# Two-layer conditioned transformer trunk with attention, Hyena mixing and mixture of experts

A Trainium2 kernel in Tile, and a series of changes to it. Each change is traced through the code, then its result is given.

The kernel runs two layers, each with a mixer of latent attention, a Hyena long convolution done by DFT matmuls and gated branches; a dense feed-forward stage ends the first layer and a routed mixture of eight experts the second. Most matmuls use F32R high and low parts in three products (`mm3`), with weights streamed from HBM and split on chip. Large activations live in 17 numbered SBUF slots that a Python list `free` hands out first in, first out, each slot being a tag with one buffer; PSUM is handed out as eight bank tags. The first `moe_pass` serves up to 128 tokens per expert, and a second pass inside `tc.If(big > 128)` serves the overflow before a final norm writes the output. The framework derives semaphores from the traced accesses, and a tile gets its slot at its first write, on a tag with one buffer only after the earlier tile of that tag is released.

## The inputs

The reference program's inputs, by name, type and shape:

~~~text
x: float32 [1, 256, 1024]
c: float32 [1, 1024]
ctx: float32 [1, 256, 1024]
c_ctx: float32 [1024]
w_mod: float32 [2, 1024, 6144]
b_mod: float32 [2, 6144]
norm1_g: float32 [2, 1024]
norm2_g: float32 [2, 1024]
w_in: float32 [2, 1024, 4256]
q_norm_g: float32 [2, 384]
kv_norm_g: float32 [2, 256]
w_uq: float32 [2, 384, 768]
w_uk: float32 [2, 256, 512]
w_uv: float32 [2, 256, 512]
hy_short_w: float32 [2, 3, 1536]
hy_short_b: float32 [2, 1536]
hy_w1: float32 [2, 17, 64]
hy_b1: float32 [2, 64]
hy_w2: float32 [2, 64, 64]
hy_b2: float32 [2, 64]
hy_w3: float32 [2, 64, 1024]
hy_freq: float32 [2, 64]
hy_decay: float32 [2, 2, 512]
hy_bias: float32 [2, 512]
w_br_attn: float32 [2, 512, 1024]
w_br_hy: float32 [2, 512, 1024]
w_out: float32 [2, 1024, 1024]
ffn_w_gate: float32 [1, 1024, 2816]
ffn_w_up: float32 [1, 1024, 2816]
ffn_w_down: float32 [1, 2816, 1024]
moe_router: float32 [1, 1024, 8]
moe_w_gate: float32 [1, 8, 1024, 2816]
moe_w_up: float32 [1, 8, 1024, 2816]
moe_w_down: float32 [1, 8, 2816, 1024]
final_g: float32 [1024]
~~~

## The kernel

This version passes the check below. Parts that the changes do not touch are left out, as marked.

~~~python
import math
from contextlib import ExitStack
import numpy as np
import concourse.bass as bass
import concourse.tile as tile
from concourse import mybir
F32 = mybir.dt.float32
F32R = mybir.dt.float32r
I32 = mybir.dt.int32
BF16 = mybir.dt.bfloat16
AF = mybir.ActivationFunctionType
OP = mybir.AluOpType
AX = mybir.AxisListType.X
D = 1024
DFF = 2816
NE = 8
EPS = 1e-6
SCALE = 96 ** -0.5
KV0, HY0, GT0 = 384, 672, 2208
MAGIC = 12582912.0
TWO_PI = 2.0 * math.pi
C1 = 6.28125
C2 = float(np.float32(np.int64((TWO_PI - C1) * 2 ** 21) / 2.0 ** 21))
C3 = TWO_PI - C1 - C2
PI_LO = 3.1415925
N_SLOT = 17
AHEAD = 2, 3
V_N1, V_N2, V_QN, V_KN, V_SB, V_HB, V_F1, V_F2, V_FR, V_SW, V_BM, V_COLS = 0, 8, 16, 19, 21, 33, 37, 38, 39, 40, 76, 124
def shape_constants():
# ... lines 30 to 36 left out
    col = np.tile(np.arange(64, dtype=np.float32), 4)
# ... lines 38 to 53 left out
    rev = np.broadcast_to(np.tile(8 - np.arange(8), 2), (128, 16))
# ... lines 55 to 58 left out
    def __init__(self, h, l, slot=None):
        self.h, self.l, self.slot = h, l, slot
class Stream:
    def __init__(self, nc, specs, raws, bufs, gone=None, raw_gone=None):
        self.nc, self.specs, self.raws, self.bufs, self.gone, self.raw_gone = nc, specs, raws, list(bufs), gone, raw_gone
        self.made, self.used, self.dead, self.ready, self.retired, self.fetched = 0, 0, 0, {}, [], []
# ... lines 65 to 91 left out
    def take(self, key, held=0):
        i = self.used
        self.used += 1
        assert self.specs[i][0] == key, (self.specs[i][0], key)
        while self.dead < i - held:
            buf = self.ready.pop(self.dead)[0]
            self.dead += 1
            if buf in self.retired:
                self.retired.remove(buf)
                self.gone(buf)
            else:
                self.bufs.append(buf)
        while self.made < len(self.specs) and self.bufs:
            self.make()
        return self.ready[i][1:]
    def retire(self, buf):
        if buf in self.bufs:
            self.bufs.remove(buf)
            self.gone(buf)
        else:
            self.retired.append(buf)
def trunk(ctx, tc, T, out, dump=None, stop=None):
    nc = tc.nc
    dump = dump or (lambda *a: None)
    consts = ctx.enter_context(tc.tile_pool(name="consts", bufs=1))
    slots = ctx.enter_context(tc.tile_pool(name="slots", bufs=1))
    small = ctx.enter_context(tc.tile_pool(name="small", bufs=1))
    psum = ctx.enter_context(tc.tile_pool(name="psum", bufs=1, space=bass.MemoryType.PSUM))
    act, dve, pool, pe = nc.scalar, nc.vector, nc.gpsimd, nc.tensor
    uid = [0]
    def nm(s):
        uid[0] += 1
        return f"{s}_{uid[0]}"
    banks, held = list(range(8)), set()
    def PS(hold=None):
        k = next(b for b in banks if b not in held)
        banks.remove(k)
        banks.append(k)
        if hold is not None:
            held.add(k)
            hold.append(k)
        return psum.tile([128, 512], F32, name=nm("ps"), tag=f"bank{k}")
    def release(hold):
        held.difference_update(hold)
        for k in hold:
            banks.remove(k)
            banks.append(k)
        hold.clear()
    free = list(range(N_SLOT))
    class Slot:
        def __init__(self, k, t):
            self.k, self.t = k, t
    def slot(dtype, shape=None, name="s"):
        k = free.pop(0)
        t = slots.tile([128] + list(shape or [2048]), dtype, name=nm(name), tag=f"slot{k}")
        return Slot(k, t)
    def drop(*ss):
        for s in ss:
            free.append(s.k)
    def tmp(tag, shape, dtype=F32, bufs=2):
        return small.tile([128] + list(shape), dtype, name=nm(tag), tag=tag, bufs=bufs)
    def f(ap):
        return ap.bitcast(F32)
    def mm(o, l, r, a, b):
        pe.matmul(o, l, r, start=a, stop=b)
    def mm3(o, lh, ll, rh, rl, a, b):
        pe.matmul(o, lh, rh, start=a, stop=False)
        pe.matmul(o, lh, rl, start=False, stop=False)
        pe.matmul(o, ll, rh, start=False, stop=b)
    def copy(i, o, src):
        if i % 2:
            dve.tensor_copy(o, src)
        else:
            act.activation(o, src, AF.Copy)
    def split(*parts):
        for h, _, src in parts:
            act.activation(h, src, AF.Copy)
        for h, l, src in parts:
            dve.tensor_tensor(l, src, f(h), OP.subtract)
    def row_bcast(t, off, n):
        return bass.AP(tensor=t.tensor, offset=t.offset + off, ap=[[0, 128], [1, n]])
    def wap(w, r0, nk, c0, ncol):
        return w[r0:r0 + nk * 128, c0:c0 + ncol].rearrange("(k p) c -> p k c", p=128)
    misc = consts.tile([128, 288], F32, name="misc")[:, 0:274]
# ... lines 176 to 178 left out
    ones_r = consts.tile([128, 128], F32R, name="ones_r")
# ... lines 180 to 183 left out
    ones_b = consts.tile([128, 1], BF16, name="ones_b")
    dve.tensor_copy(ones_b, t[:, 0:1])
    mhalf = consts.tile([128, 4], F32, name="mhalf")
    dve.memset(mhalf, -0.5)
    condT = consts.tile([128, 8, 2], F32, name="condT")
    vecs = consts.tile([128, 2, V_COLS], F32, name="vecs")
    modA = {}
    invS = [consts.tile([128, 4], F32, name=f"invS{l}") for l in range(2)]
# ... lines 192 to 229 left out
    def vcol(l, a, n=1):
        return vecs[:, l, a:a + n]
    consts.tile([128, 24], F32, name="fill")
    raw_t = consts.tile([128, 4, 1024], F32, name="raw")
    hl_t = [consts.tile([128, 2, 1024], F32R, name=f"hl{i}") for i in range(3)]
    ri = [0]
    def raw_next():
        ri[0] += 1
        return raw_t[:, (ri[0] - 1) % 4, :]
# ... lines 239 to 254 left out
        def hy(c):
            specs.append((("hy", l, c), 1024, [(0, 1024, wap(w, 0, 8, HY0 + c * 128, 128), 8)], None))
        def qk(p):
            specs.append((("qk", l, p), 1024,
                          [(0, 576, wap(T["w_uq"][l], 0, 3, p * 192, 192), 3),
                           (576, 832, wap(T["w_uk"][l], 0, 2, p * 128, 128), 2)], qk_parts))
# ... lines 261 to 295 left out
        def back():
            for buf in bufs:
                ws.retire(buf)
        return back
    def set_mod(key, sc, sh):
        neg = consts.tile([128, 8], F32, name="neg_%d_%d_%d" % key)
        dve.tensor_scalar(neg, sh, -1.0, None, OP.mult)
        modA[key] = (sc, sh, neg)
    def mod_first(loads, norms, done):
# ... lines 305 to 309 left out
        sel = consts.tile([128, 2, 2], F32, name="sel")
# ... lines 311 to 314 left out
        cols = [[consts.tile([128, 8], F32, name=f"{n}_0_{c}") for n in ("sc1", "sh1", "neg1")] for c in range(2)]
# ... lines 316 to 376 left out
        def last():
            finish(acc[0])
            drop(acc[0])
        last.defer = True
        return steps + [last]
    def defer(fn):
        fn.defer = True
        bg.insert(0, fn)
    def fin_feature(l, kind, ncond, dst, then=None):
        def go(acc):
            parts = []
            for c in range(ncond):
# ... lines 389 to 406 left out
    bc = {}
    def fin_bcast(l, kind, ncond, key, half=0):
        def go(acc):
            if key not in bc:
                bc[key] = slot(F32, [2, 1024], "bc")
# ... lines 412 to 439 left out
    def run_bg_to(*key):
        while key not in done:
            bg.pop(0)()
    def flush_bg():
        while bg:
            bg.pop(0)()
    def mod_cols(l, kind, ncond):
        return [consts.tile([128, 8], F32, name=f"mod{kind}_{l}_{c}") for c in range(ncond)]
    def queue_norm_mods(l, which, ncond):
# ... lines 449 to 451 left out
        def then():
            for c in range(ncond):
                dve.scalar_tensor_tensor(sc[c], sc[c], 1.0, vcol(l, vrow, 8), OP.add, OP.mult)
                set_mod((which, l, c), sc[c], sh[c])
        bg.extend(mod_task(l, ksc, ncond, fin_feature(l, ksc, ncond, lambda c: sc[c], then)))
    def rstd_of(ss, n, width):
        dve.tensor_scalar(ss, ss, 1.0 / width, EPS, OP.mult, OP.add)
        pool.tensor_tensor(ss, ss, mhalf[:, 0:n], OP.pow)
    class Norm:
        def __init__(self, src, b0, parts):
            self.src, self.c0, self.parts = src, b0 * 128, parts
            self.sq = tmp("sq", [2, 4], bufs=3)
            self.ss = tmp("ss", [4], bufs=4)
            self.xn = self.nT = None
        def squares(self, i, k):
            n = D // self.parts
            junk = tmp("P", [512], bufs=6)
            act.activation(junk[:, :n], self.src[:, i, k * n:(k + 1) * n], AF.Square, accum_out=self.sq[:, i, k:k + 1])
        def rstd(self, i):
            v = self.ss[:, i:i + 1]
            dve.tensor_reduce(v, self.sq[:, i, 0:self.parts], axis=AX, op=OP.add)
            rstd_of(v, 1, D)
        def scale(self, i):
            if self.xn is None:
                self.xn = slot(F32, [2, 1024], "xn")
            self.rstd(i)
            dve.tensor_scalar(self.xn.t[:, i, :], self.src[:, i, :], self.ss[:, i:i + 1], None, OP.mult)
        def transpose(self, q):
            p = PS()
            p3 = p.rearrange("p (j t) -> p j t", j=2)
            for j in range(2):
                c = (q * 2 + j) * 128
                for i in range(2):
                    pe.transpose(p3[:, j, i * 128:(i + 1) * 128], self.xn.t[:, i, c:c + 128], ident)
            if q == 3:
                drop(self.xn)
            return p3
        def keep(self):
            ps = [self.transpose(q) for q in range(4)]
            self.nT = slot(F32, [8, 256], "nT")
            for q in range(4):
                copy(q, self.nT.t[:, 2 * q:2 * q + 2, :], ps[q])
        def evac(self, q, src, ab, hTh, hTl):
            t = tmp("t2", [2, 256], bufs=3)
            part = [[x[q // 2].t[:, q % 2 * 2 + j, self.c0:self.c0 + 256] for x in (hTh, hTl)] for j in range(2)]
# ... lines 497 to 505 left out
            dve.scalar_tensor_tensor(part[1][1], src[:, 1, :], a1, t[:, 1, :], OP.mult, OP.subtract)
        def finish(self, ab, hTh, hTl):
            ps = [self.transpose(q) for q in range(4)]
            for q in range(4):
                self.evac(q, ps[q], ab, hTh, hTl)
    def hT_views(hTh, hTl):
        return (lambda kc: hTh[kc // 4].t[:, kc % 4, :]), (lambda kc: hTl[kc // 4].t[:, kc % 4, :])
    def load_dft(name, q=pool, now=True):
        raw = slot(F32, [2, 512], "dft")
        q.dma_start(out=raw.t, in_=T[name].rearrange("(k p) c -> p k c", p=128))
        return split_dft(raw) if now else raw
    def split_dft(raw):
        s = slot(F32R, [2, 2, 512], "dfts")
        split((s.t[:, 0], s.t[:, 1], raw.t))
        drop(raw)
        return s
    def filter_steps(l, state, q):
        P = {}
# ... lines 524 to 546 left out
        def s1():
            w = P["w"].t
            p = PS()
            mm(p[0:64, 0:256], w[0:17, 0:64], w[0:17, 128:384], True, True)
            sine(p, V_F1, w[0:64, 384:640])
        def s2():
# ... lines 553 to 557 left out
            E = P["E"] = slot(F32, [2, 1024], "E")
# ... lines 559 to 588 left out
        def s5():
# ... lines 590 to 595 left out
            K = slot(F32, [2, 2, 512], "K")
            hs, ls = P["AB"]
            F = P["F"].t
# ... lines 599 to 618 left out
    def mixer(l, hTh, hTl, state, hooks, fsteps, in_q=None):
        N = 512 if l == 0 else 256
        NS = N // 256
        H, L = hT_views(hTh, hTl)
# ... lines 623 to 654 left out
        def to_T(toks, nb, nk, gain, dst):
            for kc in range(nk):
                p = PS()
                for tb in range(nb):
                    pe.transpose(p[:, tb * 128:(tb + 1) * 128], toks[tb][:, kc * 128:(kc + 1) * 128], ident)
                h, lo = dst(kc)
                g = vcol(l, gain + kc)
                act.activation(h, p[:, :nb * 128], AF.Copy, scale=g)
                dve.scalar_tensor_tensor(lo, p[:, :nb * 128], g, f(h), OP.mult, OP.subtract)
# ... lines 664 to 691 left out
        if l == 0:
            z = slot(F32, [4, 512], "z")
            zv = z.t
        else:
            z = qtab
            zv = z.t[:, 2:4].rearrange("p a (b t) -> p (a b) t", b=2)
        x0 = []
        vbuf = {}
        def proj_block(key, n):
            wh, wl = (t.rearrange("p (k c) -> p k c", k=8) for t in ws.take(key))
            p = PS()
            for kc in range(8):
                mm3(p[:, :n], wh[:, kc], wl[:, kc], H(kc)[:, :n], L(kc)[:, :n], kc == 0, kc == 7)
            return p
        def short_conv(p, c, u):
            p3 = p[:, :N].rearrange("p (s t) -> p s t", s=NS)
            u3 = u.rearrange("p (s t) -> p s t", s=NS)
            for k in (0, 2):
                act.activation(pads[k // 2][:, :NS, 1:257], p3, AF.Copy, scale=vcol(l, V_SW + 12 * k + c))
            act.activation(u, p[:, :N], AF.Identity, bias=vcol(l, V_SB + c), scale=vcol(l, V_SW + 12 + c))
            for k in (0, 2):
                pool.tensor_tensor(u3, u3, pads[k // 2][:, :NS, k:k + 256], OP.add)
        def unit(c):
# ... lines 715 to 720 left out
            if c < 4:
                vbuf[c] = u
            else:
                pool.tensor_tensor(zv[:, c - 4, :N], vbuf.pop(c - 4)[:, :N], u[:, :N], OP.mult)
        units = [0, 4, 1, 5, 2, 6, 3, 7, 8, 9, 10, 11]
        def next_unit():
            if units:
                unit(units.pop(0))
        next_unit()
        if l == 1:
            kv_T()
        if fsteps:
            fsteps.pop(0)()
        next_unit()
        if fsteps:
            fsteps.pop(0)()
        K = state["K"]
        cq = Pair(N, "cq")
        to_T(cq_tok, N // 128, 3, V_QN, lambda kc: (cq.h[:, kc, :], cq.l[:, kc, :]))
        vt = slot(F32, [4, 512], "vt")
        wh, wl = (t.rearrange("p (k c) -> p k c", k=2) for t in ws.take(("uv", l)))
        for kb in range(4):
            p = PS()
            for kc in range(2):
                mm3(p, ckv.t[:, 0, kc, kb * 128:(kb + 1) * 128], ckv.t[:, 1, kc, kb * 128:(kb + 1) * 128],
                    wh[:, kc], wl[:, kc], kc == 0, kc == 1)
            copy(kb, vt.t[:, kb, :], p)
        qt = slot(F32R, [2, 2, 512], "qt")
        pt = slot(F32, [2, 4, 256], "pt")
        oT = Pair(N, "oT")
        def qpart(pr):
            c = pr % 2 * 256 if l else 0
            return qt.t[:, :, :, c:c + N]
        def proj_pair(pr):
            wh, wl = ws.take(("qk", l, pr))
            k, q = kt[pr % len(kt)], qpart(pr)
            wqh, wql = (t[:, 0:768].rearrange("p (k e c) -> p k e c", k=3, e=2) for t in (wh, wl))
            wkh, wkl = (t[:, 768:1024].rearrange("p (k c) -> p k c", k=2) for t in (wh, wl))
            p = PS()
            for kc in range(2):
                mm3(p, wkh[:, kc], wkl[:, kc], ckv.t[:, 0, kc, :], ckv.t[:, 1, kc, :], kc == 0, kc == 1)
            split(*[(k.t[r, e, 0, :], k.t[r, e, 1, :], p[r, :]) for e, r in ((0, slice(0, 64)), (1, slice(64, 128)))])
            parts = []
            for e in range(2):
                p = PS()
                for kc in range(3):
                    mm3(p[:, :N], wqh[:, kc, e], wql[:, kc, e], cq.h[:, kc, :], cq.l[:, kc, :], kc == 0, kc == 2)
                t = tmp("t2", [512], bufs=3)
                dve.tensor_tensor(t[:, :N], p[:, :N], qtab.t[:, e, :N], OP.mult)
                parts.append((q[:, e, 0], q[:, e, 1], t[:, :N]))
            split(*parts)
        prob = {}
        def scores(h):
            e = h % 2
            q, k = qpart(h // 2), kt[h // 2 % len(kt)].t
            qh, ql, kh, kl = q[:, e, 0], q[:, e, 1], k[:, e, 0], k[:, e, 1]
            st = tmp("st", [3, 4], bufs=3)
            groups = [(PS(), slice(0, 512), [0]), (PS(), slice(0, 512), [1])]
            if l == 0:
                groups.append((PS(), slice(256, 512), [2, 3]))
            for p, ks, blks in groups:
                n = 512 // len(blks)
                for i, b in enumerate(blks):
                    mm3(p[:, i * n:(i + 1) * n], qh[:, b * 128:(b + 1) * 128], ql[:, b * 128:(b + 1) * 128],
                        kh[:, ks], kl[:, ks], True, True)
                b0, nb = blks[0], len(blks)
                dve.reduce_max(st[:, 0, b0:b0 + nb], p.rearrange("p (b k) -> p b k", b=nb), axis=AX)
                dve.tensor_scalar(st[:, 0, b0:b0 + nb], st[:, 0, b0:b0 + nb], -SCALE, None, OP.mult)
            res = []
            for p, ks, blks in groups:
                n, b0, nb = 512 // len(blks), blks[0], len(blks)
                P = tmp("P", [512], bufs=6)
                for i, b in enumerate(blks):
                    act.activation(P[:, i * n:(i + 1) * n], p[:, i * n:(i + 1) * n], AF.Exp, bias=st[:, 0, b:b + 1],
                                   scale=SCALE, accum_out=st[:, 1, b:b + 1])
                dve.reciprocal(st[:, 2, b0:b0 + nb], st[:, 1, b0:b0 + nb])
                for i, b in enumerate(blks):
                    v = P[:, i * n:(i + 1) * n]
                    dve.tensor_scalar(v, v, st[:, 2, b:b + 1], None, OP.mult)
                res.append(P)
            prob[h] = res
        def probs_T(h):
            res = prob.pop(h)
            for half in range(2):
                p = PS()
                p3 = p.rearrange("p (k q) -> p k q", k=2)
                for k in range(2):
                    for i in range(2):
                        kb = half * 2 + k
                        pe.transpose(p3[:, k, i * 128:(i + 1) * 128], res[i][:, kb * 128:(kb + 1) * 128], ident)
                copy(half, pt.t[:, h % 2, half * 2:half * 2 + 2, :], p3)
            if l == 0:
                p = PS()
                p3 = p.rearrange("p (k q) -> p k q", k=2)
                for k in range(2):
                    for i in range(2):
                        pe.transpose(p3[:, k, i * 128:(i + 1) * 128], res[2][:, i * 256 + k * 128:i * 256 + (k + 1) * 128], ident)
                copy(h, ptc[h % 2], p3)
        def values(pr):
            po = PS()
            def mms(q, src, kb, a, b):
                for e in range(2):
                    c = pr * 128 + e * 64
                    mm(po[e * 64:e * 64 + 64, q], vt.t[:, kb, c:c + 64], src(pr * 2 + e), a, b)
            for kb in range(4):
                mms(slice(0, 256), lambda h: pt.t[:, h % 2, kb, :], kb, kb == 0, kb == 3)
            if l == 0:
                for k in range(2):
                    mms(slice(256, 512), lambda h: ptc[h % 2][:, k], 2 + k, k == 0, k == 1)
            split((oT.h[:, pr, :], oT.l[:, pr, :], po[:, :N]))
        if l == 0:
            ptc = [qtab.t[:, 2 + e].rearrange("p (k q) -> p k q", k=2) for e in range(2)]
        pairs = {}
        def gate(n, j):
            p = proj_block((n, l, j), N)
            if l == 0:
                g = tmp("P", [512], bufs=6)
            elif n == "ga":
                pairs[j] = tmp("P", [2, 256], bufs=6)
                g = pairs[j][:, 0]
            else:
                g = pairs.pop(j)[:, 1]
            act.activation(g[:, :N], p[:, :N], AF.Sigmoid)
            return g
        def z_T():
            for b in range(N // 128):
                p = PS()
                for j in range(4):
                    pe.transpose(p[:, j * 128:(j + 1) * 128], zv[:, j, b * 128:(b + 1) * 128], ident)
                split((zt[0][:, b, :], zt[1][:, b, :], p))
        ahead = 2 - (l == 0)
        proj_pair(0)
        next_unit()
        scores(0)
        if ahead == 2:
            scores(1)
            proj_pair(1)
        next_unit()
        for h in range(8):
            probs_T(h)
            if h + ahead < 8:
                scores(h + ahead)
            pr = h // 2 + ahead
            if h % 2 == 0 and pr < 4:
                proj_pair(pr)
            if h == 4:
                drop(ckv)
                x0.append(slot(F32, [4, 512], "x0"))
            if h == 6:
                drop(qt, *kt, *cq.s)
                Fraw = load_dft("k_fwd", pool, False)
            if h == 7:
                Fd = split_dft(Fraw)
                zts = [slot(F32R, [4, 512], "zt") for _ in range(NS)]
                zt = [zts[0].t, zts[1].t] if l == 0 else [zts[0].t[:, 0:2], zts[0].t[:, 2:4]]
                z_T()
            next_unit()
            if h % 2:
                values(h // 2)
        drop(vt, pt)
        if l == 0:
            drop(qtab)
        dump(f"oT{l}", oT)
        dump(f"z{l}", z)
        Graw = load_dft("k_inv", pool, False)
        between = ([[], ["ga0"], ["gh0"], ["ga1", "gh1"]], [["ga0"], ["gh0", "ga1", "gh1", "ga2", "gh2"]])[l]
        early = {}
        Y = []
        for s in range(NS):
            yh, yl = slot(F32R, [2, 2, 512], "Yh"), slot(F32R, [2, 2, 512], "Yl")
            Y.append((yh, yl))
            for kb in range(2):
                zs = []
                for cs in range(2):
                    p = PS()
                    c0 = cs * 256 + kb * 128
                    for tb in range(2):
                        mm3(p, Fd.t[:, 0, tb, c0:c0 + 128], Fd.t[:, 1, tb, c0:c0 + 128],
                            zt[0][:, s * 2 + tb, :], zt[1][:, s * 2 + tb, :], tb == 0, tb == 1)
                    zs.append(p)
                for cs, op in ((0, OP.subtract), (1, OP.add)):
                    t1, t2 = tmp("u", [512], bufs=2), tmp("t2", [512], bufs=3)
                    dve.tensor_tensor(t1, zs[0], K.t[:, cs, kb, :], OP.mult)
                    dve.tensor_tensor(t2, zs[1], K.t[:, 1 - cs, kb, :], OP.mult)
                    pool.tensor_tensor(t1, t1, t2, op)
                    split((yh.t[:, cs, kb, :], yl.t[:, cs, kb, :], t1))
                if s == 0 and kb == 0:
                    Gd = split_dft(Graw)
                for key in between.pop(0):
                    early[key] = gate(key[:2], int(key[2]))
        drop(Fd, K, *zts)
        oh = Pair(N, "oh")
        for j in range(4):
            p = PS()
            for s in range(NS):
                i = 0
                for cs in range(2):
                    for kb in range(2):
                        mm3(p[:, s * 256:(s + 1) * 256], Y[s][0].t[:, cs, kb, j * 128:(j + 1) * 128],
                            Y[s][1].t[:, cs, kb, j * 128:(j + 1) * 128],
                            Gd.t[:, 0, kb, cs * 256:(cs + 1) * 256], Gd.t[:, 1, kb, cs * 256:(cs + 1) * 256], i == 0, i == 3)
                        i += 1
            t = tmp("u", [512], bufs=2)
            dve.tensor_scalar(t[:, :N], zv[:, j, :N], vcol(l, V_HB + j), None, OP.mult)
            dve.scalar_tensor_tensor(t[:, :N], p[:, :N], invS[l][:, j:j + 1], t[:, :N], OP.mult, OP.add)
            dve.tensor_tensor(t[:, :N], t[:, :N], x0[0].t[:, j, :N], OP.mult)
            split((oh.h[:, j, :], oh.l[:, j, :], t[:, :N]))
        drop(Gd, z, x0[0], *[a for y in Y for a in y])
        dump(f"oh{l}", oh)
        mT = [Pair(N, "mT") for _ in range(2)]
# ... lines 931 to 944 left out
    def out_proj(l, MH, ML, res, g, done, tail, ready=None):
        nb = 4 if l == 0 else 2
        def piece(cb, i, held=0):
            return [t.rearrange("p (k c) -> p k c", k=4) for t in ws.take(("out", l, cb, i), held)]
        def mms(p, tb, i, w):
            t = slice(tb * 128, (tb + 1) * 128)
            for kk in range(4):
                kc = i * 4 + kk
                mm3(p[:, 0:256], MH(kc)[:, t], ML(kc)[:, t], w[0][:, kk], w[1][:, kk], kc == 0, kc == 7)
        def finish(tb, cb, p):
            c = slice(cb * 256, (cb + 1) * 256)
            add_res(res(tb)[:, c], p[:, 0:256], g(tb)[:, c])
            done(tb, cb)
# ... lines 958 to 974 left out
    def add_res(x, p, g):
        t = tmp("t2", [512], bufs=3)
        n = p.shape[1]
        dve.tensor_tensor(t[:, :n], p, g, OP.mult)
        dve.tensor_tensor(x, x, t[:, :n], OP.add)
    setup_vectors()
    starts, rows0 = setup_rows()
    consts.tile([128, 56], F32, name="end")
    pads.extend(consts.tile([128, 2, 258], F32, name=f"pad{i}") for i in range(2))
    for t in pads:
        dve.memset(t[:, :, 0:258:257], 0.0)
    def load_tok(name, q):
        s = slot(F32, [2, 1024], name)
        src = T[name][0] if len(T[name].shape) == 3 else T[name]
        q.dma_start(out=s.t, in_=src.rearrange("(b p) d -> p b d", p=128))
        return s
    def alloc_hT():
        return [slot(F32R, [4, 512], "hTh") for _ in range(2)], [slot(F32R, [4, 512], "hTl") for _ in range(2)]
# ... lines 993 to 1008 left out
    def norm_step(q, kc):
# ... lines 1010 to 1016 left out
        elif kc < 4:
            norms[kc - 2].keep()
            if kc == 3:
                rows0()
                hT.extend(alloc_hT())
    def half(q):
        for k in (2 * q, 2 * q + 1):
            for n, c in zip(norms, range(2)):
                n.evac(k, n.nT.t[:, 2 * k:2 * k + 2, :], modA[1, 0, c], *hT)
            if k < 3:
                ws.make()
# ... lines 1028 to 1068 left out
    H, L = hT_views(hTh, hTl)
# ... lines 1070 to 1074 left out
    def fin_both(kind):
        def go(acc):
            fin_bcast(1, kind, 1, "n", kind - 3)(acc)
            fin_feature(1, kind, 1, lambda c: n2[kind])(acc)
        return go
# ... lines 1080 to 1082 left out
    def piece(n, j, held=0):
        return [t.rearrange("p (k c) -> p k c", k=8) for t in ws.take((n, j), held)]
    def mms(p, w, cols):
        for kc in range(8):
            mm3(p[:, cols], w[0][:, kc], w[1][:, kc], H(kc)[:, cols], L(kc)[:, cols], kc == 0, kc == 7)
    def swiglu(j, ps):
        t = tmp("P", [512], bufs=6)
        act.activation(t, ps[0], AF.Silu)
        dve.tensor_tensor(asl[j // 4].t[:, j % 4, :], t, ps[1], OP.mult)
# ... lines 1092 to 1121 left out
    def a_parts(blk):
        return sps[blk % 3 if blk < 21 else 3].t
# ... lines 1124 to 1131 left out
    def piece(hh, j, held=0):
        w = [t.rearrange("p (k c) -> p k c", k=2) for t in ws.take(("down", hh, j), held)]
        next_a()
        return w
    def mms(ps, hh, j, w, tb):
        t = slice(tb * 128, (tb + 1) * 128)
        for kk in range(2):
            sp = a_parts(11 * hh + j)[:, kk]
            mm3(ps[tb], sp[:, 0, t], sp[:, 1, t], w[0][:, kk], w[1][:, kk], j == 0 and kk == 0, j == 10 and kk == 1)
    def finish(ps, hh, tb):
        c = slice(hh * 512, (hh + 1) * 512)
        add_res(streams[tb // 2].t[:, tb % 2, c], ps[tb], g2.t[:, tb // 2, c])
        norms[tb // 2].squares(tb % 2, hh)
# ... lines 1145 to 1182 left out
    def ctx_norm():
        ncx.finish(modA[1, 1, 1], hTh, hTl)
        drop(cs_)
    gg, nn = bc["g"], bc["n"]
    rt = consts.tile([128, 2, 8, 8], F32, name="rt")
    brow = consts.tile([128, 8], F32, name="brow")
# ... lines 1189 to 1206 left out
    def moe_stream():
        res = []
        def halves(h, raw, l):
            return [(h[:, c:c + 1024], raw[:, c:c + 1024], l[:, c:c + 1024]) for c in (0, 1024)]
        for e in range(NE):
            for blk, (c0, width, nk) in enumerate(blocks):
                for n in ("gate", "up"):
                    for k0 in range(0, 8, nk):
                        res.append(((n, e, blk, k0), 2048,
                                    [(0, 2048, wap(T["moe_w_" + n][0][e], k0 * 128, nk, c0, width), nk)], None))
            for fb in range(11):
                res.append((("down", e, fb), 2048, [(0, 2048, wap(T["moe_w_down"][0][e], fb * 256, 2, 0, 1024), 2)], None))
        res[-1] = (("down", NE - 1, 10), 2048, [(k * 1024, k * 1024 + 1024, T["moe_w_down"][0][NE - 1, 2560 + k * 128:2688 + k * 128], None)
                                                for k in range(2)], halves)
        def raw_gone(raw):
            if wanted[0] and id(raw) in lent_raw:
                wanted[0] -= 1
                drop(lent_raw.pop(id(raw)))
            else:
                raws.append(raw)
        return Stream(nc, res, lambda: raws.pop(0), [Buf(*hl) for hl in zip(hls[0::2], hls[1::2])], None, raw_gone)
# ... lines 1228 to 1242 left out
    route = consts.tile([128, 10, 16], F32, name="route")
# ... lines 1244 to 1252 left out
    def logits2(tb, cb, v):
        for j in range(2):
            kc = cb * 2 + j
            mm(lgp[tb][:, 0:8], v[:, j, :], rt[:, 1, kc, :], kc == 0, kc == 7)
# ... lines 1257 to 1269 left out
    def ready():
        rest = [t.rearrange("p a b -> p (a b)") for t in hl_t]
        rest.insert(0, rest.pop(hl_bufs.index(ws.bufs[0])))
        hls.extend(rest)
        wm.bufs.append(Buf(hls[4], hls[5]))
        wm.make()
# ... lines 1276 to 1293 left out
    for i in range(2):
        v = xA.t[:, i, :]
        dve.scalar_tensor_tensor(v, xA.t[:, i, :], nrm.ss[:, i:i + 1], nn.t[:, 0, :], OP.mult, OP.add)
        act.activation(h2[0].t[:, i, :], v, AF.Copy)
        for k in range(4):
            c = slice(k * 256, (k + 1) * 256)
            pool.tensor_tensor(h2[1].t[:, i, c], v[:, c], f(h2[0].t[:, i, c]), OP.subtract)
        dve.scalar_tensor_tensor(lg[:, i, :], lgp[i][:, 0:8], nrm.ss[:, i:i + 1], brow, OP.mult, OP.add)
    release(hold)
    drop(xA, xTr, nn)
    sm = consts.tile([128, 8, 2], F32, name="sm")
    m1, r1, m2, r2, dd, w1, w2 = (sm[:, i, :] for i in range(7))
    rev3 = rev.rearrange("p (b e) -> p b e", b=2)
    def b8(v):
        return v.unsqueeze(2).to_broadcast([128, 2, 8])
# ... lines 1309 to 1316 left out
    mask_b = consts.tile([128, 2, 8], BF16, name="mask_b")
    dve.tensor_tensor(mask_b, oh1, oh2, OP.add)
    dve.tensor_tensor(mask, oh1, oh2, OP.add)
    p = PS()
    mm(p[:, 0:8], upper_b, mask_b[:, 0, :], True, True)
    mm(p[:, 8:16], upper_b, mask_b[:, 1, :], True, False)
    mm(p[:, 8:16], ones_bb, mask_b[:, 0, :], False, True)
    mm(p[:, 16:24], ones_bb, mask_b[:, 0, :], True, False)
    mm(p[:, 16:24], ones_bb, mask_b[:, 1, :], False, True)
    dve.tensor_copy(rank, p[:, 0:16].rearrange("p (b e) -> p b e", b=2))
    mx = consts.tile([128, 1], F32, name="mx")
    dve.reduce_max(mx, p[:, 16:24], axis=AX)
    cnt = consts.tile([128, 1], I32, name="cnt")
    def weights():
        dve.tensor_copy(cnt, mx)
        dve.tensor_scalar(rank2, rank, 128.0, None, OP.subtract)
        dve.tensor_tensor(dd, m2, m1, OP.subtract)
        act.activation(dd, dd, AF.Exp)
        dve.tensor_scalar(w1, dd, 1.0, None, OP.add)
        dve.reciprocal(w1, w1)
        dve.tensor_tensor(w2, dd, w1, OP.mult)
        dve.tensor_tensor(comb, oh1, b8(w1), OP.mult)
        dve.tensor_tensor(tt, oh2, b8(w2), OP.mult)
        dve.tensor_tensor(comb, comb, tt, OP.add)
    dump("rank", rank)
    if stop == "rank":
        return
    xT = [slot(F32R, [8, 256], "xT") for _ in range(2)]
    aT, yh = [], []
    def moe_pass(rk, wm, after_gather=None):
        def AT(fc):
            return aT[fc // 8].t[:, 0, fc % 8, :], aT[fc // 8].t[:, 1, fc % 8, :]
        def AT2(blk, n):
            return [aT[blk // 2].t[:, i, blk % 2 * 4:blk % 2 * 4 + n, :] for i in range(2)]
        sel, PTs, wslot, last = {}, {}, {}, []
        def select(pr):
            t = tmp("P", [2, 2, 128], F32R, bufs=6)
            for b in range(2):
                for e in range(2):
                    k = pr * 2 + e
                    dve.tensor_scalar(t[:, b, e, :], iota, rk[:, b, k:k + 1], mask[:, b, k:k + 1], OP.is_equal, OP.mult)
            sel[pr] = t
        def gather(pr):
            t = sel[pr]
            for q in range(4):
                for x in range(2):
                    p = PS()
                    for j in range(2):
                        kc = q * 2 + j
                        for b in range(2):
                            mm(p[:, j * 256:(j + 1) * 256], h2[x].t[:, b, kc * 128:(kc + 1) * 128],
                               t[:, b].rearrange("p e s -> p (e s)"), b == 0, b == 1)
                    dst = xT[x].t[:, q * 2:q * 2 + 2, :].rearrange("p k s -> p (k s)")
                    if pr == 0 and x:
                        last[:] = [dve.tensor_copy(dst, p).ins]
                    else:
                        act.activation(dst, p, AF.Copy)
            pt_t = tmp("P", [2, 256], F32R, bufs=6)
            p = PS()
            for e in range(2):
                for b in range(2):
                    pe.transpose(p[:, e * 256 + b * 128:e * 256 + (b + 1) * 128], f(t[:, b, e, :]), ident)
            act.activation(pt_t, p.rearrange("p (e s) -> p e s", e=2), AF.Copy)
            PTs[pr] = pt_t
        def slot_weights(pr):
            t = sel[pr]
            p = PS()
            ws_t = tmp("wsl", [2], bufs=2)
            for e in range(2):
                for b in range(2):
                    mm(p[:, e:e + 1], f(t[:, b, e, :]), comb[:, b, pr * 2 + e:pr * 2 + e + 1], b == 0, b == 1)
            dve.tensor_copy(ws_t, p[:, 0:2])
            wslot[pr] = ws_t
        def residual():
            ident_r = tmp("P", [128], F32R, bufs=6)
            dve.tensor_copy(ident_r, ident)
            parts = [t.t.rearrange("p k s -> p (k s)").rearrange("p (b d) -> p b d", b=2) for t in xT]
            split((*parts, xs.t))
            for b in range(2):
                for hh in range(2):
                    for t in parts:
                        mm(acc[b][hh], ident_r, t[:, b, hh * 512:(hh + 1) * 512], False, False)
        pend = []
        def flush(keep=0):
            while len(pend) > keep:
                pend.pop(0)()
        def scatter(e):
            pr, ei = divmod(e, 2)
            PT = PTs[pr]
            def go():
                for b in range(2):
                    for hh in range(2):
                        c = slice(hh * 512, (hh + 1) * 512)
                        for k in range(2):
                            mm(acc[b][hh], PT[:, ei, b * 128:(b + 1) * 128], yh[0].t[:, k, c], e == 0 and k == 0, e == NE - 1 and k == 1)
            return go
        def act_T(blk, a, n):
            def go():
                p = PS()
                for j in range(n):
                    pe.transpose(p[:, j * 128:(j + 1) * 128], a[:, j * 128:(j + 1) * 128], ident)
                split((*AT2(blk, n), p[:, 0:n * 128].rearrange("p (j s) -> p j s", j=n)))
            return go
        select(0)
        gather(0)
        if after_gather:
            after_gather()
            with tc.issue_after(last[0]):
                wm.bufs.append(Buf(hls[6], hls[7]))
                wm.make()
            wm.fetch()
        for e in range(NE):
            pr, ei = divmod(e, 2)
            if ei == 1 and pr < 3:
                select(pr + 1)
            s = slice(ei * 128, (ei + 1) * 128)
            for blk, (_, width, nk) in enumerate(blocks):
                ps = []
                for n in ("gate", "up"):
                    ps.append(PS()[:, 0:width])
                    for k0 in range(0, 8, nk):
                        wh, wl = (t.rearrange("p (k c) -> p k c", k=nk) for t in wm.take((n, e, blk, k0)))
                        for k in range(nk):
                            kc = k0 + k
                            mm3(ps[-1], xT[0].t[:, kc, s], xT[1].t[:, kc, s], wh[:, k], wl[:, k], kc == 0, kc == 7)
                if len(aT) <= blk // 2:
                    aT.append(slot(F32R, [2, 8, 128], "aT"))
                if e == 0 and blk in (0, 2, 5):
                    wanted[0] += 1
                flush(1)
                if blk == 1 and ei == 0:
                    slot_weights(pr)
                t, a = tmp("u", [512], bufs=2)[:, 0:width], tmp("t2", [512], bufs=3)[:, 0:width]
                act.activation(t, ps[0], AF.Silu)
                dve.tensor_tensor(a, t, ps[1], OP.mult)
                pend.append(act_T(blk, a, width // 128))
            hold = []
            py = [PS(hold), PS(hold)]
            for fb in range(11):
                wh, wl = (t.rearrange("p (k c) -> p k c", k=2) for t in wm.take(("down", e, fb)))
                todo = []
                for kk in range(2):
                    ah, al = AT(fb * 2 + kk)
                    for hh in range(2):
                        c = slice(hh * 512, (hh + 1) * 512)
                        mm(py[hh], ah, wh[:, kk, c], fb == 0 and kk == 0, False)
                        mm(py[hh], al, wh[:, kk, c], False, False)
                        todo.append((py[hh], ah, wl[:, kk, c], False, fb == 10 and kk == 1))
                for args in todo:
                    mm(*args)
                flush(max(0, 1 - fb))
                if fb == 1 and ei == 1 and pr < 3:
                    gather(pr + 1)
                if fb == 3 and e == NE - 1:
                    residual()
            if not yh:
                yh.append(slot(F32R, [2, 1024], "yh"))
            wsl = wslot[pr][:, ei:ei + 1]
            for hh in range(2):
                c = slice(hh * 512, (hh + 1) * 512)
                v = tmp("u", [512], bufs=2)
                dve.scalar_tensor_tensor(v, py[hh], wsl, gg.t[:, 1, c], OP.mult, OP.mult)
                split((yh[0].t[:, 0, c], yh[0].t[:, 1, c], v))
            release(hold)
            pend.append(scatter(e))
        flush()
    acc = [[PS(hold) for _ in range(2)] for _ in range(2)]
    moe_pass(rank, wm, weights)
    big = nc.values_load(cnt[0:1, 0:1], min_val=0, max_val=256)
    with tc.If(big > 128):
        for b in range(2):
            for hh in range(2):
                dve.tensor_copy(xs.t[:, b, hh * 512:(hh + 1) * 512], acc[b][hh])
        moe_pass(rank2, moe_stream())
    drop(*xT, *aT, *yh, *h2)
    fo = slot(F32, [2, 1024], "fo")
    nrm = Norm(None, 0, 2)
    for b in range(2):
        for k in range(2):
            junk = tmp("P", [512], bufs=6)
            act.activation(junk, acc[b][k], AF.Square, accum_out=nrm.sq[:, b, k:k + 1])
        nrm.rstd(b)
    for b in range(2):
        for k in range(2):
            c = slice(k * 512, (k + 1) * 512)
            dve.scalar_tensor_tensor(fo.t[:, b, c], acc[b][k], nrm.ss[:, b:b + 1], gg.t[:, 0, c], OP.mult, OP.mult)
            nc.sync.dma_start(out=out[0, b * 128:(b + 1) * 128, c], in_=fo.t[:, b, c])
INS = ["x", "c", "ctx", "c_ctx", "w_mod", "b_mod", "norm1_g", "norm2_g", "w_in", "q_norm_g", "kv_norm_g", "w_uq", "w_uk",
       "w_uv", "hy_short_w", "hy_short_b", "hy_w1", "hy_b1", "hy_w2", "hy_b2", "hy_w3", "hy_freq", "hy_decay", "hy_bias",
       "w_br_attn", "w_br_hy", "w_out", "ffn_w_gate", "ffn_w_up", "ffn_w_down", "moe_router", "moe_w_gate", "moe_w_up",
       "moe_w_down", "final_g"]
def kernel(**inputs):
    import concourse.bacc as bacc
    from concourse.bass_utils import run_bass_kernel_spmd
    nc = bacc.Bacc("TRN2", target_bir_lowering=False, num_devices=1)
    arrays, T = {}, {}
    for name, a in [(n, np.ascontiguousarray(inputs[n])) for n in INS] + list(shape_constants().items()):
        arrays[f"in_{name}_dram"] = a
        T[name] = nc.dram_tensor(f"in_{name}_dram", a.shape, mybir.dt.from_np(a.dtype), kind="ExternalInput").ap()
    out = nc.dram_tensor("out_0_dram", (1, 256, 1024), F32, kind="ExternalOutput").ap()
    with tile.TileContext(nc) as tc:
        with ExitStack() as ctx:
            trunk(ctx, tc, T, out)
    r = run_bass_kernel_spmd(nc, [arrays], core_ids=[0])
    return r.results[0]["out_0_dram"]
~~~

## The check

Each version is built for the chip and then run in the instruction-level simulator with its race detector on. The run must end, and the outputs must be finite and agree with the reference within bounds. A version can fail by a data race (a PSUM bank conflict among them), a semaphore race, a deadlock, NaN or inf, wrong values, a read of memory that it has not written, or a refusal by the build. The simulator fills memory that was never written with NaN and refuses most reads of bytes that still belong to an earlier tile. Tile gives a tile its slot at its first write; tiles of one tag take their slots in the order in which the code first writes them, while other ready work may be reordered; a deadlock over slots is found when the kernel is built.

## Change 1, to the kernel above

This one passes the check and is taken as given; a later change starts from it.

~~~diff
--- before.py
+++ after.py
@@ -737,16 +737,20 @@
         K = state["K"]
         cq = Pair(N, "cq")
         to_T(cq_tok, N // 128, 3, V_QN, lambda kc: (cq.h[:, kc, :], cq.l[:, kc, :]))
-        vt = slot(F32, [4, 512], "vt")
+        vt = [slot(F32R, [4, 512], "vt") for _ in range(2)]
         wh, wl = (t.rearrange("p (k c) -> p k c", k=2) for t in ws.take(("uv", l)))
         for kb in range(4):
             p = PS()
             for kc in range(2):
                 mm3(p, ckv.t[:, 0, kc, kb * 128:(kb + 1) * 128], ckv.t[:, 1, kc, kb * 128:(kb + 1) * 128],
                     wh[:, kc], wl[:, kc], kc == 0, kc == 1)
-            copy(kb, vt.t[:, kb, :], p)
+            split((vt[0].t[:, kb, :], vt[1].t[:, kb, :], p))
         qt = slot(F32R, [2, 2, 512], "qt")
-        pt = slot(F32, [2, 4, 256], "pt")
+        if l == 0:
+            pts = slot(F32R, [2, 4, 256], "pt")
+            pt = [(pts.t[:, 0], pts.t[:, 1])]
+        else:
+            pt = [[x[i].t[:, :, 256:512] for x in (hTh, hTl)] for i in range(2)]
         oT = Pair(N, "oT")
         def qpart(pr):
             c = pr % 2 * 256 if l else 0
@@ -801,6 +805,7 @@
             prob[h] = res
         def probs_T(h):
             res = prob.pop(h)
+            pth, ptl = pt[h % len(pt)]
             for half in range(2):
                 p = PS()
                 p3 = p.rearrange("p (k q) -> p k q", k=2)
@@ -808,28 +813,28 @@
                     for i in range(2):
                         kb = half * 2 + k
                         pe.transpose(p3[:, k, i * 128:(i + 1) * 128], res[i][:, kb * 128:(kb + 1) * 128], ident)
-                copy(half, pt.t[:, h % 2, half * 2:half * 2 + 2, :], p3)
+                split((pth[:, half * 2:half * 2 + 2, :], ptl[:, half * 2:half * 2 + 2, :], p3))
             if l == 0:
                 p = PS()
                 p3 = p.rearrange("p (k q) -> p k q", k=2)
                 for k in range(2):
                     for i in range(2):
                         pe.transpose(p3[:, k, i * 128:(i + 1) * 128], res[2][:, i * 256 + k * 128:i * 256 + (k + 1) * 128], ident)
-                copy(h, ptc[h % 2], p3)
-        def values(pr):
+                split((ptc[0], ptc[1], p3))
+        def values(h):
+            pr, e = divmod(h, 2)
+            pth, ptl = pt[h % len(pt)]
             po = PS()
-            def mms(q, src, kb, a, b):
-                for e in range(2):
-                    c = pr * 128 + e * 64
-                    mm(po[e * 64:e * 64 + 64, q], vt.t[:, kb, c:c + 64], src(pr * 2 + e), a, b)
+            c = slice(pr * 128, (pr + 1) * 128)
             for kb in range(4):
-                mms(slice(0, 256), lambda h: pt.t[:, h % 2, kb, :], kb, kb == 0, kb == 3)
+                mm3(po[:, 0:256], vt[0].t[:, kb, c], vt[1].t[:, kb, c], pth[:, kb, :], ptl[:, kb, :], kb == 0, kb == 3)
             if l == 0:
                 for k in range(2):
-                    mms(slice(256, 512), lambda h: ptc[h % 2][:, k], 2 + k, k == 0, k == 1)
-            split((oT.h[:, pr, :], oT.l[:, pr, :], po[:, :N]))
+                    mm3(po[:, 256:512], vt[0].t[:, 2 + k, c], vt[1].t[:, 2 + k, c], ptc[0][:, k], ptc[1][:, k], k == 0, k == 1)
+            r = slice(e * 64, e * 64 + 64)
+            split((oT.h[r, pr, :], oT.l[r, pr, :], po[r, :N]))
         if l == 0:
-            ptc = [qtab.t[:, 2 + e].rearrange("p (k q) -> p k q", k=2) for e in range(2)]
+            ptc = [x[:, 3, :].rearrange("p (k q) -> p k q", k=2) for x in (cq.h, cq.l)]
         pairs = {}
         def gate(n, j):
             p = proj_block((n, l, j), N)
@@ -867,19 +872,29 @@
                 drop(ckv)
                 x0.append(slot(F32, [4, 512], "x0"))
             if h == 6:
-                drop(qt, *kt, *cq.s)
+                drop(qt, *kt)
+                if l == 0:
+                    drop(qtab)
+                else:
+                    drop(*cq.s)
                 Fraw = load_dft("k_fwd", pool, False)
             if h == 7:
                 Fd = split_dft(Fraw)
                 zts = [slot(F32R, [4, 512], "zt") for _ in range(NS)]
                 zt = [zts[0].t, zts[1].t] if l == 0 else [zts[0].t[:, 0:2], zts[0].t[:, 2:4]]
                 z_T()
-            next_unit()
-            if h % 2:
-                values(h // 2)
-        drop(vt, pt)
+            if l == 0:
+                next_unit()
+                values(h)
+            else:
+                if h > 0:
+                    values(h - 1)
+                next_unit()
+        if l == 1:
+            values(7)
+        drop(*vt)
         if l == 0:
-            drop(qtab)
+            drop(pts, *cq.s)
         dump(f"oT{l}", oT)
         dump(f"z{l}", z)
         Graw = load_dft("k_inv", pool, False)
~~~

## Change 2, on top of change 1

~~~diff
--- before.py
+++ after.py
@@ -1498,24 +1498,27 @@
     acc = [[PS(hold) for _ in range(2)] for _ in range(2)]
     moe_pass(rank, wm, weights)
     big = nc.values_load(cnt[0:1, 0:1], min_val=0, max_val=256)
-    with tc.If(big > 128):
+    fo = xs
+    nrm = Norm(None, 0, 2)
+    def last_norm():
+        for b in range(2):
+            for k in range(2):
+                c = slice(k * 512, (k + 1) * 512)
+                act.activation(fo.t[:, b, c], acc[b][k], AF.Square, accum_out=nrm.sq[:, b, k:k + 1])
+            nrm.rstd(b)
+        for b in range(2):
+            for k in range(2):
+                c = slice(k * 512, (k + 1) * 512)
+                dve.scalar_tensor_tensor(fo.t[:, b, c], acc[b][k], nrm.ss[:, b:b + 1], gg.t[:, 0, c], OP.mult, OP.mult)
+                nc.sync.dma_start(out=out[0, b * 128:(b + 1) * 128, c], in_=fo.t[:, b, c])
+    with tc.If(big > 128, preferred_fallthrough_block=False) as more:
         for b in range(2):
             for hh in range(2):
                 dve.tensor_copy(xs.t[:, b, hh * 512:(hh + 1) * 512], acc[b][hh])
         moe_pass(rank2, moe_stream())
-    drop(*xT, *aT, *yh, *h2)
-    fo = slot(F32, [2, 1024], "fo")
-    nrm = Norm(None, 0, 2)
-    for b in range(2):
-        for k in range(2):
-            junk = tmp("P", [512], bufs=6)
-            act.activation(junk, acc[b][k], AF.Square, accum_out=nrm.sq[:, b, k:k + 1])
-        nrm.rstd(b)
-    for b in range(2):
-        for k in range(2):
-            c = slice(k * 512, (k + 1) * 512)
-            dve.scalar_tensor_tensor(fo.t[:, b, c], acc[b][k], nrm.ss[:, b:b + 1], gg.t[:, 0, c], OP.mult, OP.mult)
-            nc.sync.dma_start(out=out[0, b * 128:(b + 1) * 128, c], in_=fo.t[:, b, c])
+        last_norm()
+    with more.Else():
+        last_norm()
 INS = ["x", "c", "ctx", "c_ctx", "w_mod", "b_mod", "norm1_g", "norm2_g", "w_in", "q_norm_g", "kv_norm_g", "w_uq", "w_uk",
        "w_uv", "hy_short_w", "hy_short_b", "hy_w1", "hy_b1", "hy_w2", "hy_b2", "hy_w3", "hy_freq", "hy_decay", "hy_bias",
        "w_br_attn", "w_br_hy", "w_out", "ffn_w_gate", "ffn_w_up", "ffn_w_down", "moe_router", "moe_w_gate", "moe_w_up",
~~~

The change moves the final norm and output DMA into `last_norm`, called in both the If and the Else branch, with `xs` as scratch and result. Two things are to be checked: whether every read of the old contents of `xs` precedes the `AF.Square` writes on either path, and whether `nrm.sq` and `nrm.ss`, made outside the branches, are validly written and read on whichever path runs.

`residual()` reads `xs` through `split((*parts, xs.t))`, once per pass, at `fb == 3` of `e == NE - 1`. On the Else path that read belongs to the first `moe_pass`, traced before the branch. On the If path four `dve.tensor_copy` calls refill all 2 x 1024 columns from `acc`, the second pass reads them in its own `residual()`, and `last_norm()` follows in the same block. `fo` is that very tile, so the tracked write-after-read edges put every `AF.Square` write behind those reads. The tile already owns its slot, so no new one is needed. Each Square result is overwritten by `dve.scalar_tensor_tensor` on the same `b` and `c` before the output DMA reads it.

`nrm.sq` and `nrm.ss` are one tile each, named by both blocks, of which one runs. Either block writes `nrm.sq[:, b, k:k + 1]` for `b` and `k` in 0 and 1. `nrm.rstd(b)` then reduces `self.sq[:, i, 0:self.parts]`, two columns, into `ss[:, b]`, which the last operation reads. Every column read was written in the block that reads it.

Verdict: it passes the check.

Result: the version passed the check.

## Change 3, on top of change 2

~~~diff
--- before.py
+++ after.py
@@ -1498,13 +1498,15 @@
     acc = [[PS(hold) for _ in range(2)] for _ in range(2)]
     moe_pass(rank, wm, weights)
     big = nc.values_load(cnt[0:1, 0:1], min_val=0, max_val=256)
-    fo = xs
-    nrm = Norm(None, 0, 2)
     def last_norm():
+        taken = list(free)
+        drop(*xT, *aT, *yh, *h2)
+        fo = slot(F32, [2, 1024], "fo")
+        nrm = Norm(None, 0, 2)
         for b in range(2):
             for k in range(2):
-                c = slice(k * 512, (k + 1) * 512)
-                act.activation(fo.t[:, b, c], acc[b][k], AF.Square, accum_out=nrm.sq[:, b, k:k + 1])
+                junk = tmp("P", [512], bufs=6)
+                act.activation(junk, acc[b][k], AF.Square, accum_out=nrm.sq[:, b, k:k + 1])
             nrm.rstd(b)
         for b in range(2):
             for k in range(2):
~~~

The change makes `last_norm` drop `xT`, `aT`, `yh` and `h2`, take its own `fo` slot, `nrm` and `junk` tiles per call, and save `free` in `taken`. Two things are to be checked: whether the slot `fo` takes in each branch is released by its earlier tile on that path, and whether the drops, traced once per branch, let `free` give out only unused slots.

`xT` is made before the first `moe_pass`, and the If block uses it again: `gather` and `residual` of the second pass write and read it. `drop(*xT, *aT, *yh, *h2)` only appends numbers to a Python list; it releases no tile. `free` has no spare slot by then (the first pass has lent ones handed back through `wanted[0] += 1`), so `fo` pops a number of `xT`, which heads the drop; the second pass uses all eight dropped tiles, so any of their numbers would do. Its first write is `dve.scalar_tensor_tensor(fo.t[:, b, c], ...)`, inside the block, and the tag has one buffer.

A tile's release depends on all its accessors. Those of `xT` lie before the If and inside it, so its single release stands behind the construct, and an If block is scheduled as one unit into which no outside instruction moves. The write of `fo` waits for the release, the release waits for the block to end, and the block ends only after that write. One slot, one holder and one waiter close the circle.

The second place is faulty as well. `taken` is never put back, so the Else call appends the same eight numbers again. The circle needs no doubled entry and already closes in the If block, which is traced first.

Verdict: it deadlocks.

Result: the version deadlocked.

~~~text
DeadlockException: Deadlock detected!
Tile fo_1610_19924 (needed by I-19941, InstTensorScalarPtr from kernel.py::1514) is waiting for a slot of tag 'slot14' of pool 'slots' (bufs=1); all of that tag's slots are held by xT_950_9527.
If the tiles on a line above must be live at the same time, raise bufs= for their tag or give some of them another tag.
  line 1537, in kernel: with tile.TileContext(nc) as tc:
~~~

## Change 4, on top of change 2

~~~diff
--- before.py
+++ after.py
@@ -1358,7 +1358,7 @@
         return
     xT = [slot(F32R, [8, 256], "xT") for _ in range(2)]
     aT, yh = [], []
-    def moe_pass(rk, wm, after_gather=None):
+    def moe_pass(rk, wm, after_gather=None, later=None):
         def AT(fc):
             return aT[fc // 8].t[:, 0, fc % 8, :], aT[fc // 8].t[:, 1, fc % 8, :]
         def AT2(blk, n):
@@ -1444,6 +1444,8 @@
             pr, ei = divmod(e, 2)
             if ei == 1 and pr < 3:
                 select(pr + 1)
+            if e == 4 and later:
+                later()
             s = slice(ei * 128, (ei + 1) * 128)
             for blk, (_, width, nk) in enumerate(blocks):
                 ps = []
@@ -1496,8 +1498,8 @@
             pend.append(scatter(e))
         flush()
     acc = [[PS(hold) for _ in range(2)] for _ in range(2)]
-    moe_pass(rank, wm, weights)
-    big = nc.values_load(cnt[0:1, 0:1], min_val=0, max_val=256)
+    big = []
+    moe_pass(rank, wm, weights, lambda: big.append(nc.values_load(cnt[0:1, 0:1], min_val=0, max_val=256)))
     fo = xs
     nrm = Norm(None, 0, 2)
     def last_norm():
@@ -1511,7 +1513,7 @@
                 c = slice(k * 512, (k + 1) * 512)
                 dve.scalar_tensor_tensor(fo.t[:, b, c], acc[b][k], nrm.ss[:, b:b + 1], gg.t[:, 0, c], OP.mult, OP.mult)
                 nc.sync.dma_start(out=out[0, b * 128:(b + 1) * 128, c], in_=fo.t[:, b, c])
-    with tc.If(big > 128, preferred_fallthrough_block=False) as more:
+    with tc.If(big[0] > 128, preferred_fallthrough_block=False) as more:
         for b in range(2):
             for hh in range(2):
                 dve.tensor_copy(xs.t[:, b, hh * 512:(hh + 1) * 512], acc[b][hh])
~~~

The change issues the `values_load` of `cnt` inside the first `moe_pass`, before expert 4, and keeps the result in `big` for the later `tc.If`. Two things are to be checked: whether the value loaded into `big[0]` stays valid on every engine until `tc.If` reads it, and whether the write of `cnt` in `weights` is ordered before the load.

`later` is passed only by the first call; `moe_pass(rank2, moe_stream())` leaves it `None`. `for e in range(NE)` is a Python loop unrolled at trace time, so `e == 4` places exactly one `values_load` call in straight-line code, outside any branch. `big[0]` is the value that `nc.values_load` returned; its registers are allocated when the kernel is built, and no printed line writes a register by hand. The compare `big[0] > 128` takes that value and stands behind four more experts in the same instruction streams, so every sequencer that takes the branch has passed its load.

`weights` is `after_gather`, called after `gather(0)` and before the expert loop. Its `dve.tensor_copy(cnt, mx)` is therefore traced before the read of `cnt[0:1, 0:1]`, and the tracked read-after-write edge makes the load wait for it. `cnt` is a `consts` tile with its own name and one buffer. `mx` comes from `dve.reduce_max(mx, p[:, 16:24], axis=AX)`, computed from the routing masks before the pass. The awaited write needs no instruction behind the load, so the earlier wait closes no circle and reads the same count.

Verdict: it passes the check.

Result: the version passed the check.

## Change 5, on top of change 2

~~~diff
--- before.py
+++ after.py
@@ -1498,19 +1498,22 @@
     acc = [[PS(hold) for _ in range(2)] for _ in range(2)]
     moe_pass(rank, wm, weights)
     big = nc.values_load(cnt[0:1, 0:1], min_val=0, max_val=256)
-    fo = xs
-    nrm = Norm(None, 0, 2)
     def last_norm():
+        taken = list(free)
+        drop(*xT, *aT, *yh, *h2)
+        fo = slot(F32, [2, 1024], "fo")
+        nrm = Norm(None, 0, 2)
         for b in range(2):
             for k in range(2):
-                c = slice(k * 512, (k + 1) * 512)
-                act.activation(fo.t[:, b, c], acc[b][k], AF.Square, accum_out=nrm.sq[:, b, k:k + 1])
+                junk = tmp("P", [512], bufs=6)
+                act.activation(junk, acc[b][k], AF.Square, accum_out=nrm.sq[:, b, k:k + 1])
             nrm.rstd(b)
         for b in range(2):
             for k in range(2):
                 c = slice(k * 512, (k + 1) * 512)
                 dve.scalar_tensor_tensor(fo.t[:, b, c], acc[b][k], nrm.ss[:, b:b + 1], gg.t[:, 0, c], OP.mult, OP.mult)
                 nc.sync.dma_start(out=out[0, b * 128:(b + 1) * 128, c], in_=fo.t[:, b, c])
+        free[:] = taken
     with tc.If(big > 128, preferred_fallthrough_block=False) as more:
         for b in range(2):
             for hh in range(2):
~~~

The change makes `last_norm` drop `xT`, `aT`, `yh` and `h2`, take its own `fo`, `nrm` and `junk` tiles per call, and restore `free` from `taken` at its end. Two things are to be checked: whether the slot both branches take for `fo` is free of its earlier tile on whichever path runs, and whether the per-branch `P`, `sq` and `ss` tiles get their slots on either path.

`taken = list(free)` is copied before the drop and written back by `free[:] = taken`, so both calls start from one list and pop the same number for `fo`: with no spare entry in `free`, one of `xT`, which heads the drop. `xT` is made before the first `moe_pass`, and the second pass inside the If writes it in `gather` and reads it in its matmuls and in `residual`. Restoring the list changes which numbers are handed out; it does not release a tile.

The release of `xT` depends on all its accessors, including those in the If block. The Else directly follows its If, so the release stands behind both. `fo` is first written by `dve.scalar_tensor_tensor(fo.t[:, b, c], ...)` inside the If block, on a tag with one buffer. That write needs the release, the release needs the block finished, and the block, scheduled as one unit, needs the write. The circle closes with one slot and its one holder.

The small tiles add nothing to it: the second pass makes and last reads its `P` tiles inside the block, so the four `junk` tiles rotate through 6 buffers there, and `sq` and `ss` have 3 and 4.

Verdict: it deadlocks.

Result: the version deadlocked.

~~~text
DeadlockException: Deadlock detected!
Tile fo_1610_19924 (needed by I-19941, InstTensorScalarPtr from kernel.py::1514) is waiting for a slot of tag 'slot14' of pool 'slots' (bufs=1); all of that tag's slots are held by xT_950_9527.
If the tiles on a line above must be live at the same time, raise bufs= for their tag or give some of them another tag.
  line 1538, in kernel: with tile.TileContext(nc) as tc:
~~~
